# A change to a kernel

A Trainium2 kernel in raw Bass. Each change is traced through the code before it is run; then its result is given, and at the end why.

## The inputs

From the reference program:

~~~python
D_MODEL = 2048
BATCH = 1
SEQ = 256
DEPTH = 2
CHUNK = 64
Q_BLOCK = 128
NORM_EPS = 1e-6
A_HEADS = 8
A_HEAD_DIM = 128
IDX_HEADS = 16
IDX_DIM = 64
TOPK_MAX = 256
POOL_WINDOWS = (2, 4, 8, 16)
POOL_GROUP = 256
POOL_WIDTH = POOL_GROUP * len(POOL_WINDOWS)
C_HEADS = 8
Q_LORA = 512
KV_LORA = 256
QK_NOPE = 128
QK_ROPE = 64
V_HEAD = 128
ROPE_THETA = 10000.0
LRU_WIDTH = 1024
LRU_BLOCKS = 8
LRU_CONV = 4
LRU_C = 8.0
D_FF = 4096
FFN_CONV = 3
A_WIDTH = A_HEADS * A_HEAD_DIM
AB_IN = 3 * A_WIDTH + IDX_HEADS * IDX_DIM + IDX_DIM + IDX_HEADS + POOL_WIDTH
AB_OUT = A_WIDTH + POOL_WIDTH
CD_IN = Q_LORA + KV_LORA + QK_ROPE + 2 * LRU_WIDTH
CD_OUT = C_HEADS * V_HEAD + LRU_WIDTH
N_EVEN = (DEPTH + 1) // 2
N_ODD = DEPTH // 2
D_MIX = D_MODEL
N_GROUPS = 4
GROUP_W = D_MIX // N_GROUPS
HEAD_DIM = 128
N_HEADS = GROUP_W // HEAD_DIM
DIFF_QK_DIM = HEAD_DIM // 2
MOBA_BLOCK = 256
MOBA_TOPK = 3
MOBA_Q_CHUNK = 64
GLA_DK = HEAD_DIM // 2
GLA_DV = HEAD_DIM
GLA_RANK = 16
def setup_inputs(seed=0):
    out = dict(first_inputs(seed))
    for name, value in second_inputs(seed + 1).items():
        if name != "x":
            out[name + "_2"] = value
    return out
def setup_inputs(seed=0):
    import zlib
    import numpy as np
    out = dict(_drawn_inputs(seed))
    spreads = {}
    factors = {'q_norm_g': 4.454,
     'kv_norm_g': 3.309,
     'lru_ba': 5.176,
     'norm_g_2': 4.965,
     'fox_fb_2': 64.0,
     'diff_lam_2': 8.0,
     'diff_norm_g_2': 8.0,
     'gla_ba_2': 7.293,
     'gla_norm_g_2': 8.0,
     'final_norm_g_2': 7.681}
    for name, (base, spread) in spreads.items():
        noise = np.random.default_rng([zlib.crc32(name.encode()), seed]).standard_normal(out[name].shape)
        drawn = base * np.exp(spread * noise) if base else spread * noise
        out[name] = jnp.asarray(drawn.astype(out[name].dtype))
    for name, factor in factors.items():
        out[name] = (out[name] * factor).astype(out[name].dtype)
    return out
~~~

## The kernel

This version passes the check below. Parts that the changes do not touch are left out, as marked.

~~~python
import concourse.bass as bass
from concourse import mybir
from contextlib import ExitStack
import numpy as np
P = 128
T = 256
KT = 16
D_MODEL = KT * P
UB = 8
RAW = 4
SPLIT = 4
BANKS = 4
# ... lines 13 to 25 left out
    at, out = 0, {}
# ... lines 27 to 49 left out
        self.post_norm = post_norm
# ... lines 51 to 54 left out
        self.last_heads = last_heads
        self.hybrid = hybrid
        self.last_gate = last_gate
        self.finish = finish
def program(nc, xT, pos, w, vec, tab, out, n_units):
# ... lines 60 to 62 left out
    with ctx:
# ... lines 64 to 69 left out
        H = sb("H", [P, 2, KT, T], f32r)
        HHI, HLO = H[:, 0], H[:, 1]
        with nc.sbuf_tensor("MR", [P, KT, T], f32r) as MR:
            pass
        M = sb("M", [P, KT, T])
# ... lines 75 to 81 left out
        RS = sb("RS", [P, T])
        BANK = [ctx.enter_context(nc.psum_tensor(f"BANK{b}", [P, 512], f32)) for b in range(8)]
        sems = {}
        def sem(name):
            if name not in sems:
                sems[name] = ctx.enter_context(nc.semaphore(name))
            return sems[name]
        def vcol(name, c):
            return V[:, bass.ds(c + VO[name], 1)]
        def tcol(name, n, at=0):
            return TB[:, TO[name] + at:TO[name] + at + n]
        ident, ones = tcol("ident", P), tcol("ones", P)
        def step_no(counts, name, n=1):
            counts[name] = counts.get(name, 0) + n
            return counts[name]
# ... lines 97 to 107 left out
        RUN_LRU = Run(16, UB, "f", "LRU", "part")
# ... lines 109 to 194 left out
        def head_small(what, h, at, n=1):
# ... lines 196 to 202 left out
        def small(at, n=1):
# ... lines 204 to 211 left out
        def short_wait(eng, c, r, u0, m):
            if r.ends_unit(m):
                eng.wait_ge(sem("unit_used"), u0 + (r.last(m) + 1) * r.blocks // UB)
# ... lines 215 to 234 left out
        GATES = (("gla", 0, 4), ("fox", 0, 4), ("diff", 0, 4), ("moba", 0, 2), ("moba", 2, 4))
# ... lines 236 to 245 left out
        def lru_halves(k):
            return BIGR[:, CD_A + k, :], BIGR[:, CD_YG + k, :]
# ... lines 248 to 266 left out
        def tick(c):
            if c.get("side"):
                next(c["side"], None)
        def drain_side(c):
            for _ in c["side"]:
                pass
            c["side"] = None
# ... lines 274 to 300 left out
            for m in range(full * BANKS, r.n):
                step(m // BANKS, m % BANKS)
        first = sum(r.n for r in (RUN_INDEX, RUN_U, RUN_Q, POOL_RUN, RUN_K, RUN_V, RUN_POOLED, RUN_HEADS))
# ... lines 304 to 313 stand in the diff
            for _ in parts:
                pass
        def begin(c, units, outputs):
            at = c.get("unit", 0), c.get("output", 0)
            c["unit"], c["output"] = at[0] + units, at[1] + outputs
# ... lines 319 to 323 left out
        def _(sp):
            for u in range(RAW):
                sp.dma_start(RING[u][:, :], w[u]).then_inc(sem(f"loaded{u}"), 16)
            with sp.Fori(1, n_units // RAW) as i:
                for s in range(RAW):
                    sp.wait_ge(sem("lo_done"), i * RAW + s - (RAW - 1))
                    sp.dma_start(RING[s][:, :], w[i * RAW + s]).then_inc(sem(f"loaded{s}"), 16)
            for u in range(n_units // RAW * RAW, n_units):
                sp.wait_ge(sem("lo_done"), u - (RAW - 1))
                sp.dma_start(RING[u % RAW][:, :], w[u]).then_inc(sem(f"loaded{u % RAW}"), 16)
            sp.wait_ge(sem("lo_done"), n_units)
            for part, (k, n) in enumerate(FINAL):
                sp.wait_ge(sem("final"), part + 1)
                sp.dma_start(out[:, k:k + n, :], M[:, k:k + n, :]).then_inc(sem("stored"), 16)
            sp.wait_ge(sem("stored"), 16 * len(FINAL))
        @block.tensor
        def _(pe):
            c = {}
            mm = nc.tensor.matmul
            def product(bank, s, kk, hi, lo, start, stop):
                for n, (wt, x) in enumerate([(WHI, hi), (WHI, lo), (WLO, hi)]):
                    last = mm(bank[:, 0:T], wt[s][:, kk, :], x, start=start and n == 0, stop=stop and n == 2)
                return last
# ... lines 347 to 363 left out
            def occupy(bank, n):
                for _ in range(n):
                    mm(bank[:, 0:T], ident, tcol("ones", T), start=True, stop=True)
            def run_q(r):
                u0, o0 = begin(c, r.units, r.n)
                for quad in range(r.n // 4):
                    pe.wait_ge(sem("bank_free"), o0 + 4 * (quad - 1) if quad else o0 - 2)
                    for k in range(0, r.blocks, 2):
                        at = u0 + quad * r.blocks // 2 + k // 2
                        pe.wait_ge(sem("lo_done"), at + 1)
# ... lines 374 to 376 left out
                        last.then_inc(sem("unit_used"), 1)
                        tick(c)
            def lead(r, u0, o0):
                banks = lead_banks(o0)
                pe.wait_ge(sem("bank_free"), o0)
# ... lines 382 to 385 left out
                for h in range(UB):
                    pe.wait_ge(sem("lo_done"), u0 + h + 1)
                    order = [(kk, o) for kk in (0, 1) for o in range(BANKS)] if h < UB - 1 else \
# ... lines 389 to 400 left out
                    last.then_inc(sem("unit_used"), 1)
# ... lines 402 to 405 left out
                    square_sums((KT - 2, KT - 1))
                else:
                    pe.wait_ge(sem("ones"), 16)
# ... lines 409 to 414 stand in the diff
                for k in tiles:
                    pe.wait_ge(sem("sq_done"), 16 * c["event"] - 15 + k)
# ... lines 417 to 435 stand in the diff
            def columns():
                c["columns"] = False
                pe.wait_ge(sem("rs_done"), c["rs_done"])
                for t in (0, 1):
                    last = mm(BANK[7][:, T + t:T + t + 1], RS[0:1, t * P:(t + 1) * P], ones[0:1, 0:1], start=True, stop=True)
                last.then_inc(sem("rs_turned"), 1)
            def run(r, beside=None, l=0):
# ... lines 443 to 445 left out
                led = BANKS if c.get("lead") else 0
                upo = r.blocks // UB
                src = {"H": lambda k: (HHI[:, k, :], HLO[:, k, :]), "HEADS": lambda k: (HHI[:, k, :], HLO[:, k, :]),
                       "MIXED": mixed, "POOLED": pooled, "LRU": lru_halves,
                       "HID": lambda k: (BIGR[:, k, :], BIGR[:, FF_T + k, :])}[r.src]
                halves = {"H": lambda k: H[:, :, k, :], "MIXED": lambda k: mixed_halves(k),
                          "HID": lambda k: BIGR[:, :, :].rearrange("p (n k) t -> p n k t", n=2)[:, :, k, :]}
                if r.src == "HID":
                    hid = step_no(c, "hid", FF_T) - FF_T
# ... lines 455 to 460 stand in the diff
                            step_v(i, j)
                        return
                    o = i * BANKS + (o0 + j)
                    if r in (RUN_POOLED, RUN_GATES) and isinstance(i, int) and i == 0:
                        pe.wait_ge(sem("bank_free"), o0 - 4 if j < 2 else o0 + 1)
                    elif not isinstance(i, int) or o >= BANKS and not (led and i == 1 and j < BANKS - 1):
                        pe.wait_ge(sem("bank_free"), o - (BANKS - 1))
                    for h in range(upo):
                        at = u0 + j * upo + h
                        pe.wait_ge(sem("lo_done"), i * (BANKS * upo) + (at + 1))
                        for kk in range(UB):
                            k = h * UB + kk
                            if c.get("normed") is not None and isinstance(i, int) and i == 0 and j == 0:
                                pe.wait_ge(sem("normed_lo"), c["normed"] + k + 1)
                            if r.src == "HID" and isinstance(i, int) and i == 0 and j == 0:
                                pe.wait_ge(sem("hid_lo"), hid + k + 1)
                            if r.src == "MIXED" and isinstance(i, int) and i == 0 and j == 0 and k in MIXED_STARTS:
# ... lines 478 to 487 stand in the diff
                            if r.wide:
                                last = product_wide(BANK[(o0 + j) % BANKS], at % SPLIT, kk, halves[r.src](k), src(k)[0], *ends)
                            else:
                                last = product(BANK[(o0 + j) % BANKS], at % SPLIT, kk, *src(k), *ends)
                        last.then_inc(sem("unit_used"), 1)
# ... lines 493 to 501 left out
                def step_v(i, j):
                    o = i * BANKS + (o0 + j)
                    if not isinstance(i, int) or o >= BANKS:
                        pe.wait_ge(sem("bank_free"), o - (BANKS - 1))
                    for h in range(2 * upo):
                        at = u0 + (j - 1) * upo + h
                        pe.wait_ge(sem("lo_done"), i * (BANKS * upo) + (at + 1))
# ... lines 509 to 512 left out
                        last.then_inc(sem("unit_used"), 1)
# ... lines 514 to 517 left out
            def short(r, ready=None):
                u0, o0 = begin(c, r.n * r.blocks // UB, r.n)
                for m in range(1, r.n, 2) if r.form == "v" else range(r.n):
                    pe.wait_ge(sem("bank_free"), o0 + m - (BANKS - 1))
                    if r.form == "v":
                        b0 = (m - 1) * r.blocks
                        if b0 % UB == 0:
                            pe.wait_ge(sem("lo_done"), u0 + b0 // UB + 1)
# ... lines 526 to 528 left out
                    else:
                        for k in range(r.blocks):
                            b = m * r.blocks + k
                            if b % UB == 0:
                                pe.wait_ge(sem("lo_done"), u0 + b // UB + 1)
# ... lines 534 to 537 left out
                    if r.ends_unit(m):
                        last.then_inc(sem("unit_used"), 1)
# ... lines 540 to 548 left out
            def post_norm(name, l, pre, pl):
                sums_by_token()
                new_tiles()
                c["lead"], c["columns"] = True, pre == "norm2"
# ... lines 553 to 555 left out
                pe.wait_ge(sem("bank_free"), o0)
# ... lines 557 to 582 left out
            def mla_norm():
                for n in (4, 2):
                    for k in range(n):
                        pe.wait_ge(sem("squared"), step_no(c, "squared"))
                        mm(BANK[7][:, 0:T], ones, TM[:, k, :], start=k == 0, stop=k == n - 1).then_inc(sem("summed"), 1)
# ... lines 588 to 591 left out
                pe.wait_ge(sem("bank_free"), o0 + RUN_C.n)
                yield from rope(MLA_ROPE[:1])
                yield from rest(5)
                pe.wait_ge(sem("bank_free"), o0 + RUN_C.n + RUN_X.n + Q_RUN.n)
# ... lines 596 to 601 left out
            def queries():
                pe.wait_ge(sem("bank_free"), c["output"] - (BANKS - 1))
# ... lines 604 to 641 left out
                pe.wait_ge(sem("bank_free"), o0 + 5)
# ... lines 643 to 677 left out
                pe.wait_ge(sem("bank_free"), v0 + 8)
# ... lines 679 to 687 left out
            def heads(kind, l, p0, v0):
# ... lines 689 to 691 left out
                pe.wait_ge(sem("bank_free"), p0)
# ... lines 693 to 702 left out
                for k in range(a.n + 2):
# ... lines 704 to 706 left out
                            pe.wait_ge(sem("bank_free"), v0 + h)
# ... lines 708 to 715 left out
                    if k < a.n:
                        if h0 + k >= 1:
                            pe.wait_ge(sem("p_masked"), h0 + k)
                        for t in (0, 1):
                            for j in range(a.sets):
                                parts = a.operands(k, t, j)
# ... lines 722 to 742 left out
            def hybrid(l):
                o0 = c["output"]
                c["side"] = together(
                    later(10, gla_levels(l, o0)), later(40, log_gates(l)),
# ... lines 747 to 752 stand in the diff
                first_norm=first_norm, run=run, index=index, windows=nothing,
                pool=lambda: (pe.wait_ge(sem("pooled"), 1), short(POOL_RUN)), attend=attend,
# ... lines 755 to 761 stand in the diff
            A = nc.scalar.activation
            def high(at, i, per):
                if isinstance(i, int) and i * per + at >= n_units:
                    return
                act.wait_ge(sem(f"loaded{at % RAW}"), i * (per * 16 // RAW) + 16 * (at // RAW + 1))
                if least(i) * per + at >= SPLIT:
                    act.wait_ge(sem("unit_used"), i * per + (at - (SPLIT - 1)))
                A(WHI[at % SPLIT][:, :, :], RING[at % RAW][:, :].rearrange("p (k n) -> p k n", k=UB), ACT.Copy)\
# ... lines 770 to 776 stand in the diff
            def halve(k, name, l):
                A(HHI[:, k, :], X[:, k, :], ACT.Identity, scale=vcol(name, KT * l + k)).then_inc(sem("normed_hi"), 1)
            def first_norm():
                for quarter in range(4):
# ... lines 781 to 784 left out
                    if quarter == 1:
                        act.dma_start(TB[:, :TO["chunk"]], tab[:, :TO["chunk"]]).then_inc(sem("ones"), 16)
# ... lines 787 to 790 left out
            def scale():
                if c.get("scale"):
                    root(RS[:, :])
                    c["scale"] = None
# ... lines 795 to 801 stand in the diff
                        high(at, 0, 0)
                    for k in (2 * p, 2 * p + 1):
                        if u0:
                            act.wait_ge(sem("x_new"), x0 + k + 1)
                        elif k % 4 == 0:
# ... lines 807 to 815 left out
                    if p >= 2:
                        high(u0 + SPLIT + p - 2, 0, 0)
                        tick(c)
                for k in (KT - 2, KT - 1):
                    square(k, X[:, k, :], taken, e)
                high(u0 + SPLIT + 6, 0, 0)
                tick(c)
# ... lines 823 to 834 stand in the diff
                    p0 = c.get("pairs", 0)
                    c["pairs"] = p0 + r.n // 2
                led = BANKS if c.get("lead") else 0
# ... lines 838 to 843 stand in the diff
                    bank = BANK[(o0 + j) % BANKS]
                    taps_led = led and r.kind == "ffn" and isinstance(i, int) and (i, j) == (1, 0)
                    ends = r.tail and isinstance(i, int) and i * BANKS + j == r.n - 1
# ... lines 847 to 857 left out
                    if r.kind == "part" or r.kind == "v" and j % 2 or r.kind == "q" and j == 3:
                        act.wait_ge(sem("unit_used"), i * per + (u0 + (j + 1) * upo))
                    if r.kind == "part":
                        A(M[:, i * BANKS + j, :], bank[:, 0:T], ACT.Copy).then_inc(sem("bank_free"), 1)
# ... lines 862 to 865 left out
                                .then_inc(sem("bank_free"), 1)
                    elif r.kind == "q" and j == 3:
                        for t, b in enumerate(quad_banks(o0, i)):
                            A(tokens(r.dst, r.n)[:, t, i * 4 * P:(i + 1) * 4 * P], b[:, :], ACT.Identity,
                              scale=small(RS_COL + t))\
# ... lines 871 to 877 stand in the diff
                        if r.kind == "add" and r.last:
                            A(M[:, k, :], X[:, k, :], ACT.Identity, scale=vcol("final", k)).then_inc(sem("gained"), 1)
                        elif r.kind == "add":
                            halve(k, "norm2", 1)
                    if r.kind == "ffn":
# ... lines 883 to 909 left out
            def short(r, leave=None, early=False):
                u0, o0 = begin(c, r.n * r.blocks // UB, r.n)
                for m in range(r.n):
# ... lines 913 to 920 left out
                        leave(m, BANK[(o0 + m) % BANKS])
                    if m == r.last(m) and r.ends_unit(m):
                        high(u0 + SPLIT + ((m + 1) * r.blocks // UB - 1), 0, 0)
# ... lines 924 to 932 stand in the diff
            def scores(o0):
                act.wait_ge(sem("bank_free"), o0)
                act.dma_start(BIG[64:128, AB_KI + 1, :], BIG[0:64, AB_MISC, :]).then_inc(sem("keys_moved"), 16)
# ... lines 936 to 945 left out
            def pool():
                o0 = c["output"]
                def leave(m, bank):
                    act.wait_ge(sem("bank_free"), o0 + m + 1)
                    A(BIGR[:, AB_U + m, :], M[:, 8 + m, :], ACT.Copy).then_inc(sem("pool_hi"), 1)
                short(POOL_RUN, leave)
            def constants():
# ... lines 953 to 955 left out
                A(small(SM + 8, 8), small(SM, 8), ACT.Exp, scale=-1.0).then_inc(sem("lru_exp"), 1)
# ... lines 957 to 960 left out
            def mla_norm(o0):
                n0 = 0
                for n, width in ((4, 512), (2, 256)):
                    act.wait_ge(sem("bank_free"), o0 + n0 + n)
# ... lines 965 to 971 left out
                    for k in range(n):
                        act.wait_ge(sem("normed"), step_no(c, "normed"))
                        A(BIGR[:, CD_NHI + n0 + k, :], TM[:, 4 + k, :], ACT.Copy).then_inc(sem("normed_hi"), 1)
                        yield
                    n0 += n
            def conv():
                for n in range(8):
                    act.wait_ge(sem("conv_done"), n + 1)
                    A(BIGR[:, CD_XL + n, :], M[:, n, :], ACT.Copy).then_inc(sem("conv_hi"), 1)
                    if n % 2:
                        yield from rest(4)
            def queries():
                copy_to = lambda at: lambda m, bank: A(big(at + m), bank[:, 0:T], ACT.Copy).then_inc(sem("bank_free"), 1)
# ... lines 985 to 988 left out
                      .then_inc(sem("bank_free"), 1))
# ... lines 990 to 998 left out
            def states():
                act.wait_ge(sem("lru_scale"), 1)
                for f, to in ((ACT.Exp, lambda n: big(CD_A + n)), (ACT.Tanh, lambda n: M[:, 8 + n, :])):
                    for n in range(8):
                        A(to(n), big(CD_GR + n), f, scale=small(LRU_C + n)).then_inc(sem("lru_a"), 1)
# ... lines 1004 to 1006 left out
                for half in (0, 4):
                    act.wait_ge(sem("lru_m2"), half // 4 + 1)
                    m2 = BIG[:, CD_GR + half:CD_GR + half + 4, :]
                    A(m2, m2, ACT.Sqrt, scale=-1.0).then_inc(sem("lru_mult"), 1)
# ... lines 1011 to 1013 left out
                    act.wait_ge(sem("bank_free"), o0 + N)
# ... lines 1015 to 1022 left out
            def hi(n, N, done):
                act.wait_ge(sem("lru_out"), done)
                A(BIGR[:, CD_A + n:CD_A + N, :], BIG[:, CD_GR + n:CD_GR + N, :], ACT.Copy).then_inc(sem("lru_hi"), 1)
            def mixer_cd():
                o0 = c["output"]
                y0 = o0 + RUN_C.n + RUN_X.n + Q_RUN.n + KN_RUN.n + KV_RUN.n + LRU_RUN.n
                free = c["unit"] + sum(r.units for r in (RUN_C, RUN_X, RUN_Y)) + 12
# ... lines 1030 to 1036 stand in the diff
                    square(m, M[:, m, :], "sq_added", e)
                short(LAST_HEADS, leave, early=True)
            def log_gates(l):
                act.wait_ge(sem("forget_abs"), l + 1)
                A(TM[32:36, 1, :], TM[32:36, 1, :], ACT.Exp, scale=-1.0).then_inc(sem("forget_exp"), 1)
# ... lines 1042 to 1055 left out
            def gla_levels(l, o0):
                q = BIG[:, Z_GQ:Z_GQ + 2, :]
                act.wait_ge(sem("bank_free"), o0 + 5)
                A(q, q, ACT.Copy, scale=64 ** -0.5).then_inc(sem("gla_scaled"), 1)
                yield
                act.wait_ge(sem("decay_abs"), l + 1)
                A(TM[:, 6:8, :], TM[:, 6:8, :], ACT.Exp, scale=-1.0).then_inc(sem("decay_exp"), 1)
# ... lines 1063 to 1077 left out
            def heads(kind, l, free=0):
# ... lines 1079 to 1081 left out
                for k in range(a.n + (3 if a.split else 1)):
                    if a.split and k >= 3:
                        act.wait_ge(sem("p_head_taken"), h0 + k - 2)
                        if k == 3:
                            act.wait_ge(sem("unit_used"), free)
                        A(HHI[:, k - 3, :], a.out(k - 3), ACT.Copy).then_inc(sem("p_head_hi"), 1)
# ... lines 1088 to 1097 left out
                    if 1 <= k <= a.n:
# ... lines 1099 to 1102 left out
                        A(turned_flat(h), BANK[6][:, 0:3 * P], ACT.Copy).then_inc(sem("p_turned_out"), 1)
# ... lines 1104 to 1107 left out
            def swap(l, n, o0):
                kind, at = TURNS[n]
                act.wait_ge(sem("bank_free"), o0 + at + 4)
                if n or l:
                    act.wait_ge(sem("roped"), len(MLA_ROPE) + 16 * l + 4 * n)
                for src, dst, rows in TURN_ROWS[kind]:
                    act.dma_start(SWAPPED[dst:dst + rows], BIG[src:src + rows, at:at + 4, :]).then_inc(sem("swapped"), 16)
                yield
            def gate(n, l, g0):
                act.wait_ge(sem("bank_free"), g0 + 4 * GROUPS.index(GATES[n][0]) + GATES[n][2])
# ... lines 1118 to 1122 left out
                A(BIGR[:, gate_out(n), :], z, ACT.Copy).then_inc(sem("mixed_hi"), 1)
                yield
            def hybrid(l):
                o0 = c["output"]
                c["gates"] = o0 + 45
                c["side"] = together(
# ... lines 1129 to 1132 left out
                    *(later(at, gate(n, l, o0 + 45)) for n, at in enumerate(GATE_AT)))
            def last_gate(l):
                drain_side(c)
                whole(gate(len(GATES) - 1, l, c["gates"]))
            schedule(Engine(
# ... lines 1138 to 1144 stand in the diff
            v = nc.vector
            TT, TS, STT = v.tensor_tensor, v.tensor_scalar, v.scalar_tensor_tensor
            def then(ins):
                ins.then_inc(sem("dve_step"), 1)
                dve.wait_ge(sem("dve_step"), step_no(c, "dve_step"))
            def low(at, i, per):
# ... lines 1151 to 1153 left out
                TT(WLO[at % SPLIT][:, :, :], RING[at % RAW][:, :].rearrange("p (k n) -> p k n", k=UB),
                   WHI[at % SPLIT][:, :, :].bitcast(f32), ALU.subtract).then_inc(sem("lo_done"), 1)
# ... lines 1156 to 1163 left out
            def mean(width, to):
                dve.wait_ge(sem("summed"), c["summed"])
# ... lines 1166 to 1172 left out
            def scale():
                if c.get("scale"):
                    squares(1)
                    mean(D_MODEL, RS[:, :])
                    dve.wait_ge(sem("root"), step_no(c, "rstd"))
                    v.reciprocal(RS[:, :], TM[:, 11, :]).then_inc(sem("rs_done"), 1)
                    dve.wait_ge(sem("rs_done"), step_no(c, "rs_done"))
                    c["scale"] = None
# ... lines 1181 to 1184 left out
            def lead(r, u0, o0, leave):
                post, (pre, pl) = c["lead"]
                if post:
                    dve.wait_ge(sem("spread"), step_no(c, "spread"))
                for p in range(UB):
                    for at in FIRST_UNITS[p] if u0 == 0 else ():
                        low(at, 0, 0)
                    for k in (2 * p, 2 * p + 1):
                        if post:
# ... lines 1194 to 1198 left out
                            TT(X[:, k, :], X[:, k, :], TM[:, 8 + k % 2, :], ALU.add).then_inc(sem("x_new"), 1)
# ... lines 1200 to 1214 left out
                for j in range(BANKS):
                    if j < BANKS - 1:
                        dve.wait_ge(sem("lead_out"), step_no(c, "lead_out"))
                    else:
                        dve.wait_ge(sem("unit_used"), u0 + UB)
# ... lines 1220 to 1222 left out
            def run(r, beside=None, l=0):
# ... lines 1224 to 1233 left out
                def scaled(i, j, bank):
                    if r.kind == "f":
# ... lines 1236 to 1238 left out
                        TT(at, at if r.wide else bank[:, 0:T], RS[:, :], ALU.mult).then_inc(sem("bank_free"), 1)
# ... lines 1240 to 1243 left out
                    both(y, bank).then_inc(sem("bank_free"), 1)
# ... lines 1245 to 1250 left out
                def step(i, j):
# ... lines 1252 to 1266 left out
                    if r.kind in ("f", "add", "ffn", "m"):
                        dve.wait_ge(sem("unit_used"), i * per + (u0 + (j + 1) * upo))
                    if r.src == "HEADS":
                        m = M[:, i * BANKS + j, :]
                        TT(m, m, bank[:, 0:T], ALU.add).then_inc(sem("bank_free"), 1)
                    if r.src == "HID":
                        both(M[:, i * BANKS + j, :], bank).then_inc(sem("bank_free"), 1)
                    if r.kind == "add":
                        x = X[:, i * BANKS + j, :]
                        if r.wide:
                            TT(x, x, bank[:, 0:T], ALU.add).then_inc(sem("half_added"), 1)
                            dve.wait_ge(sem("half_added"), i * BANKS + (a0 + j + 1))
                            TT(x, x, bank[:, T:2 * T], ALU.add).then_inc(sem("bank_free"), 1)
                        else:
                            TT(x, x, bank[:, 0:T], ALU.add).then_inc(sem("bank_free"), 1)
# ... lines 1282 to 1295 left out
                led = BANKS if c.get("lead") else 0
# ... lines 1297 to 1310 left out
            def short(r, leave=None):
                u0, o0 = begin(c, r.n * r.blocks // UB, r.n)
                for m in range(r.n):
# ... lines 1314 to 1316 left out
                    elif not r.ends_unit(m):
                        step_no(c, "short_out")
                    if r is LAST_HEADS and m == r.n - 1:
                        c["owed"] = u0 + SPLIT + (r.n * r.blocks // UB - 1)
# ... lines 1321 to 1327 stand in the diff
                dve.wait_ge(sem("root"), step_no(c, "rstd"))
                then(v.reciprocal(small(RECIP_COL, 2), small(ROOT_COL, 2)))
# ... lines 1330 to 1335 stand in the diff
            def scores(o0):
                dve.wait_ge(sem("bank_free"), o0)
                k = BIG[:, AB_MISC, :]
# ... lines 1339 to 1380 left out
                        .then_inc(sem("bank_free"), 1)
                    dve.wait_ge(sem("bank_free"), o0 + m + 1)
# ... lines 1383 to 1452 left out
                    dve.wait_ge(sem("bank_free"), o0 + n + 2)
# ... lines 1454 to 1469 left out
            def lru():
                o0 = c["output"]
                def leave(m, bank):
                    if m >= 8:
                        dve.wait_ge(sem("bank_free"), o0 + m + 1)
                        TT(M[:, m - 8, :], M[:, m - 8, :], TM[:, m % 4, :], ALU.mult).then_inc(sem("lru_in"), 1)
# ... lines 1476 to 1507 left out
            def gated(n, N, done):
                dve.wait_ge(sem("lru_gelu"), done)
                h = BIG[:, CD_GR + n:CD_GR + N, :]
                TT(h, h, BIG[:, CD_YG + n:CD_YG + N, :], ALU.mult).then_inc(sem("lru_out"), 1)
            def low_half(n, N, done):
                dve.wait_ge(sem("lru_hi"), done)
                TT(BIGR[:, CD_YG + n:CD_YG + N, :], BIG[:, CD_GR + n:CD_GR + N, :],
                   BIGR[:, CD_A + n:CD_A + N, :].bitcast(f32), ALU.subtract).then_inc(sem("lru_lo"), N - n)
            def rope(tiles):
                for n, (k, rot, cos, sin) in enumerate(tiles):
                    g = step_no(c, "rope")
                    dve.wait_ge(sem("rope_done"), g)
                    TT(TM[:, 10 + n % 2, :], BANK[5][:, 0:T], sin, ALU.mult).then_inc(sem("rope_read"), 1)
# ... lines 1521 to 1550 left out
                TT(M[:, m, :], M[:, m, :], bank[:, 0:T], ALU.add).then_inc(sem("bank_free"), 1)
# ... lines 1552 to 1560 left out
                v.tensor_tensor_scan(e, TB[rows, TO["ones"]:TO["ones"] + T], x, 0.0, ALU.mult, ALU.add)\
# ... lines 1562 to 1602 left out
            def gla_levels(l):
# ... lines 1604 to 1614 left out
                    last = v.tensor_tensor_scan(CUM[:, i, :], tcol("ones", T), TM[:, 4 + i, :], 0.0, ALU.mult, ALU.add)
# ... lines 1616 to 1621 left out
                for n, B in enumerate(LEVELS):
                    if n:
                        dve.wait_ge(sem("level_ready"), n0 + n)
                    if B:
# ... lines 1626 to 1629 left out
                        TT(e[:, 1], ref, even, ALU.subtract).then_inc(sem("decays"), 1)
# ... lines 1631 to 1733 left out
            def gate(n, l):
                done = len(GATES) * l + n + 1
                z, x = BIG[:, gate_z(n), :], BIG[:, gate_out(n), :]
                dve.wait_ge(sem("silu"), done)
# ... lines 1738 to 1742 left out
                dve.wait_ge(sem("mixed_hi"), done)
# ... lines 1744 to 1746 left out
            def hybrid(l):
                c["side"] = together(
                    later(10, gla_levels(l)), later(36, log_gates(l)),
                    *(later(at, turn(l, n)) for n, at in enumerate((47, 56, 63, 71))),
                    later(62, heads("fox", l)), later(77, gla_heads(l)), later(80, heads("diff", l)),
                    later(104, heads("moba", l)), later(105, diff_norm(l)),
                    *(later(at + 1, gate(n, l)) for n, at in enumerate(GATE_AT)))
            def last_gate(l):
# ... lines 1755 to 1764 stand in the diff
                run=run, index=index, windows=lambda: None, pool=pool, attend=attend, attended=lambda: drain_side(c),
                post_norm=post_norm, mixer_cd=mixer_cd, queries=queries, lru=lru,
                first_heads=lambda: short(FIRST_HEADS, add_partial), last_heads=lambda: short(LAST_HEADS, add_partial),
                hybrid=hybrid, last_gate=last_gate, finish=finish))
        @block.gpsimd
        def _(pool):
# ... lines 1771 to 1775 left out
            def run(r, beside=None, l=0):
# ... lines 1777 to 1780 left out
                if r.kind == "ffn":
# ... lines 1782 to 1784 left out
                    def scaled(i, j):
                        y = TM[:, 8 + j, :]
                        pool.wait_ge(sem("bank_free"), i * BANKS + (o0 + j + 1))
                        g.tensor_tensor(y, y, RS[:, :], ALU.mult).then_inc(sem("y_scaled"), 1)
                    def gate(i, k):
                        done = i * 2 + (p0 + k + 1)
                        pool.wait_ge(sem("gelu_done"), done)
                        a = TM[:, 6 + k % 2, :]
                        g.tensor_tensor(a, TM[:, 4 + k % 2, :], TM[:, 2 * (k % 2) + 1, :], ALU.mult).then_inc(sem("gated"), 1)
                        pool.wait_ge(sem("gated"), done)
                        g.tensor_copy(BIGR[:, i * 2 + k, :], a).then_inc(sem("hid_hi"), 1)
                        pool.wait_ge(sem("hid_hi"), done)
# ... lines 1797 to 1804 left out
                    gate(0, 0)
                    groups(pool, c, r, step, led=BANKS)
                    gate(r.n // BANKS, -1)
# ... lines 1808 to 1819 stand in the diff
                pool.wait_ge(sem("bank_free"), RUN_INDEX.n + RUN_U.n)
                for gr in range(4):
                    u = BIG[:, AB_U + 2 * gr:AB_U + 2 * gr + 2, :]
                    src = u
                    for lev in range(gr + 1):
# ... lines 1825 to 1828 left out
                        src = dst
# ... lines 1830 to 1840 left out
            def hybrid(l):
# ... lines 1842 to 1850 left out
                g.tensor_copy(M[64:128, 12:16, :], k[64:128]).then_inc(sem("keys_halved"), 1)
            nothing = lambda *a, **k: None
            schedule(Engine(
                first_norm=sums, run=run, index=nothing, windows=windows, pool=nothing, attend=nothing, attended=nothing,
                post_norm=nothing, mixer_cd=nothing, queries=nothing, lru=nothing, first_heads=nothing,
                last_heads=sums, hybrid=hybrid, last_gate=nothing, finish=nothing))
def columns(a):
    return np.ascontiguousarray(a.reshape(-1, P).T)
def stream(a):
    K, N = a.shape
    b = a.reshape(K // P, P, N // P, P).transpose(2, 0, 1, 3).reshape(-1, UB, P, P)
    return b.transpose(0, 2, 1, 3).reshape(-1, P, UB * P)
# ... lines 1863 to 1870 left out
def stream_led(a):
    return np.concatenate([stream_quads(a[:, :4 * P]), stream(a[:, 4 * P:])])
def turn(half, dim):
    r = np.zeros((P, P), np.float32)
    for at in range(0, P, dim):
# ... lines 1876 to 1883 left out
    for at in range(0, P, dim):
# ... lines 1885 to 1911 left out
    def rows(a, at=0):
# ... lines 1913 to 1929 left out
def weights(i):
    parts = []
# ... lines 1932 to 1937 left out
    def ffn(l):
        up = i["ffn_up"][l].reshape(D_MODEL, 2, FF_T, P).transpose(0, 2, 1, 3).reshape(D_MODEL, 2 * FF_T * P)
        return [stream_led(up), stream(i["ffn_down"][l])]
    parts += [stream(i["ab_w_out"][0][1024:]), stream(i["ab_w_out"][0][:1024])] + ffn(0)
    cq, ckv, kr, x, y = np.split(i["cd_w_in"][0], np.cumsum([512, 256, 64, 1024]), 1)
    parts += [stream_led(np.concatenate([cq, ckv, kr, kr], 1)), stream(x)]
    up = i["w_q_up"][0].reshape(512, 8, 192)
    parts += [stream(np.concatenate([up[:, :, :P].reshape(512, 1024), up[:, :, P:].reshape(512, 512)], 1))]
    up = i["w_kv_up"][0].reshape(256, 8, 256)
# ... lines 1947 to 1953 stand in the diff
        first = np.concatenate([pad(np.concatenate([ga, ga, ff], 1), P), gq, gk, fq, fk, dq, dk, mq, mk], 1)
        parts += [stream(first) if l else stream_led(first)]
        parts += [stream_quads(np.concatenate([fv, gv, dv, mv], 1))]
        out = i["w_out_2"][l]
        parts += [stream(a) for a in (gg, fg, dg, mg, np.concatenate([out[1536:], out[:1536]]))]
# ... lines 1959 to 1974 left out
~~~

## The check

Each version is built for the chip and then run in the instruction-level simulator with its race detector on. The run must end, and the outputs must be finite and agree with the reference within bounds. A version can fail by a data race, a semaphore race, a deadlock, NaN or inf, wrong values, a read of memory that it has not written, or a refusal by the build. The simulator fills memory that was never written with NaN and refuses most reads of bytes that still belong to an earlier tile.

## Change 1, to the kernel above

~~~diff
--- before.py
+++ after.py
@@ -304,10 +304,15 @@
         second = sum(r.n for r in (*FFN[0], RUN_C, RUN_X, Q_RUN, KN_RUN, KV_RUN, LRU_RUN, RUN_Y, RUN_LRU, FIRST_HEADS, LAST_HEADS))
         UP_OUTPUTS = first, first + second
         SUMMED_ADDED = (0, 1, 3, 5, 7, 9, 10)
+        ADDED = (15, 15, 15, 13, 15, 15, 15)
+        def added_until(n):
+            return sum(ADDED[:n])
         FIRST_UNITS = ((0,), (1, 2), (3,)) + ((),) * 5
         FINAL = ((0, 4), (4, 4), (8, 4), (12, 2), (14, 2))
         def lead_banks(o0):
             return [BANK[4], BANK[5], BANK[6], BANK[(o0 + 3) % BANKS]]
+        def lru_banks(o0):
+            return [BANK[(o0 + o) % BANKS] for o in range(BANKS)]
         def quad_banks(o0, quad):
             return [BANK[(o0 + 2 * (quad % 2) + t) % BANKS] for t in (0, 1)]
         def whole(parts):
@@ -409,6 +414,22 @@
                     sums()
                 step_no(c, "rs_done")
                 c["normed"] = None
+            def lead_lru(u0, o0):
+                banks = lru_banks(o0)
+                pe.wait_ge(sem("bank_free"), o0)
+                for h in range(4):
+                    pe.wait_ge(sem("lo_done"), u0 + h + 1)
+                    order = [(kk, o) for kk in (0, 1) for o in range(BANKS)] if h < 3 else \
+                            [(kk, o) for o in range(BANKS) for kk in (0, 1)]
+                    for kk, o in order:
+                        k = 2 * h + kk
+                        if o == 0:
+                            pe.wait_ge(sem("lru_lo"), k + 1)
+                        last = product(banks[o], (u0 + h) % SPLIT, 4 * kk + o, *lru_halves(k), k == 0, k == UB - 1)
+                        if k == UB - 1 and o < BANKS - 1:
+                            last.then_inc(sem("lru_lead_out"), 1)
+                    last.then_inc(sem("unit_used"), 1)
+                    tick(c)
             def square_sums(tiles):
                 if tiles[0] == 0:
                     step_no(c, "event")
@@ -417,19 +438,23 @@
                     last = mm(BANK[7][:, 0:T], ones, TM[:, k % 4, :], start=k == 0, stop=k == KT - 1)
                     last.then_inc(sem("sq_read" if k < KT - 1 else "summed"), 1)
             def sums():
-                pe.wait_ge(sem("sq_added"), 15 * step_no(c, "added"))
+                pe.wait_ge(sem("sq_added"), added_until(step_no(c, "added")))
                 mm(BANK[7][:, 0:T], ones, TM[:, 4, :], start=True, stop=False)
                 pe.wait_ge(sem("sq_done"), 16 * step_no(c, "event"))
                 mm(BANK[7][:, 0:T], ones, TM[:, 3, :], start=False, stop=True).then_inc(sem("summed"), 1)
             def sums_by_token():
                 at = lambda t: BANK[7][:, T + t:T + t + 1]
                 tokens_of = lambda tile, t: TM[:, tile, t * P:(t + 1) * P]
-                pe.wait_ge(sem("sq_added"), 15 * step_no(c, "added"))
-                mm(at(0), tokens_of(4, 0), ones[:, 0:1], start=True, stop=False)
-                pe.wait_ge(sem("sq_done"), 16 * step_no(c, "event"))
-                mm(at(0), tokens_of(3, 0), ones[:, 0:1], start=False, stop=True)
-                mm(at(1), tokens_of(4, 1), ones[:, 0:1], start=True, stop=False)
-                mm(at(1), tokens_of(3, 1), ones[:, 0:1], start=False, stop=True).then_inc(sem("summed"), 1)
+                n = step_no(c, "added")
+                pe.wait_ge(sem("sq_added"), added_until(n))
+                done = 16 * step_no(c, "event")
+                for t in (0, 1):
+                    mm(at(t), tokens_of(4, t), ones[:, 0:1], start=t == 0, stop=False)
+                for k in range(ADDED[n - 1], 16):
+                    pe.wait_ge(sem("sq_done"), done - 15 + k)
+                    for t in (0, 1):
+                        last = mm(at(t), tokens_of(k % 4, t), ones[:, 0:1], start=False, stop=k == 15 and t == 1)
+                last.then_inc(sem("summed"), 1)
             def spread(bank):
                 pe.wait_ge(sem("diagonal"), step_no(c, "diagonal"))
                 mm(bank[:, 0:T], ones, TM[:, 11, :], start=True, stop=True).then_inc(sem("spread"), 1)
@@ -455,6 +480,9 @@
                 if led:
                     c["lead"] = False
                     lead(r, u0, o0)
+                if r is RUN_LRU:
+                    lead_lru(u0, o0)
+                    led = BANKS
                 def step(i, j):
                     if r.form == "v":
                         if j % 2:
@@ -478,10 +506,6 @@
                                 pe.wait_ge(sem("mixed_lo"), step_no(c, "mixed"))
                             if r.src == "POOLED" and isinstance(i, int) and i == 0 and j == 0:
                                 pe.wait_ge(sem("pool_lo"), k + 1)
-                            if r.src == "LRU" and isinstance(i, int) and i == 0 and j == 0:
-                                if k == 0:
-                                    occupy(BANK[o0 % BANKS], 7)
-                                pe.wait_ge(sem("lru_lo"), k + 1)
                             if r.src == "HEADS" and isinstance(i, int) and i == 0 and j == 0:
                                 pe.wait_ge(sem("p_head_lo"), k + 1)
                             ends = k == 0, k == r.blocks - 1
@@ -747,6 +771,9 @@
                     later(62, heads("fox", l, o0 + 13, o0 + 33)), later(76, gla_heads(l, o0 + 29)),
                     later(80, heads("diff", l, o0 + 21, o0 + 41)), later(104, heads("moba", l, o0 + 29, o0 + 45)),
                     later(105, head_norm(M[:, 4:8, :], (BANK[5], BANK[5]))))
+            def finish():
+                sums_by_token()
+                spread(BANK[c["output"] % BANKS])
             nothing = lambda *a, **k: None
             head_ready = lambda at: lambda k: pe.wait_ge(sem("p_head_lo"), HEADS_AB + at + k + 1)
             schedule(Engine(
@@ -755,7 +782,7 @@
                 attended=lambda: drain_side(c), post_norm=post_norm, mixer_cd=mixer_cd, queries=queries, lru=lru,
                 first_heads=lambda: short(FIRST_HEADS, head_ready(0)),
                 last_heads=lambda: short(LAST_HEADS, head_ready(4)),
-                hybrid=hybrid, last_gate=lambda l: drain_side(c), finish=sums))
+                hybrid=hybrid, last_gate=lambda l: drain_side(c), finish=finish))
         @block.scalar
         def _(act):
             c = {}
@@ -770,7 +797,7 @@
                     .then_inc(sem("hi_done"), 1)
             def square(k, x, taken, n):
                 if k >= 4:
-                    act.wait_ge(sem(taken), 15 * n + (k - 3))
+                    act.wait_ge(sem(taken), n + (k - 3))
                 A(TM[:, k % 4, :], x, ACT.Square).then_inc(sem("sq_done"), 1)
             def table_of_roots():
                 A(small(ROOT_1), ones[:, 0:1], ACT.Sqrt)
@@ -795,7 +822,7 @@
             def lead(r, u0):
                 name, l = c["lead"]
                 taken = "sq_read" if u0 else "sq_added"
-                e = step_no(c, "lead_event" if u0 else "added") - 1
+                e = 15 * (step_no(c, "lead_event") - 1) if u0 else added_until(step_no(c, "added") - 1)
                 x0 = step_no(c, "x_new", KT) - KT if u0 else 0
                 for p in range(UB):
                     for at in FIRST_UNITS[p] if u0 == 0 else ():
@@ -823,12 +850,24 @@
                 scale()
                 high(u0 + SPLIT + 7, 0, 0)
                 tick(c)
+            def lead_lru(u0, o0):
+                for h in range(3):
+                    high(u0 + SPLIT + h, 0, 0)
+                    tick(c)
+                for o, bank in enumerate(lru_banks(o0)):
+                    if o < BANKS - 1:
+                        act.wait_ge(sem("lru_lead_out"), o + 1)
+                    else:
+                        act.wait_ge(sem("unit_used"), u0 + 4)
+                    A(M[:, o, :], bank[:, 0:T], ACT.Copy).then_inc(sem("bank_free"), 1)
+                high(u0 + SPLIT + 3, 0, 0)
+                tick(c)
             def run(r, beside=None, l=0):
                 u0, o0 = begin(c, r.units, r.n)
                 upo = r.blocks // UB
                 per = BANKS * upo
                 if r.kind in ("m", "add"):
-                    e = step_no(c, "added") - 1
+                    e = added_until(step_no(c, "added") - 1)
                     if r.kind == "m" or r.last:
                         table_of_roots()
                 if r.kind == "ffn":
@@ -838,6 +877,9 @@
                 if led:
                     lead(r, u0)
                     c["lead"] = None
+                if r is RUN_LRU:
+                    led = BANKS
+                    lead_lru(u0, o0)
                 if r.kind == "q":
                     act.wait_ge(sem("rs_columns"), step_no(c, "rs_columns"))
                 def step(i, j):
@@ -871,7 +913,7 @@
                                 .then_inc(sem("bank_free"), 2)
                     elif r.kind in ("m", "add"):
                         if not isinstance(i, int) or i:
-                            act.wait_ge(sem("sq_added"), i * BANKS + (15 * e + j - 3))
+                            act.wait_ge(sem("sq_added"), i * BANKS + (e + j - 3))
                         act.wait_ge(sem("bank_free"), i * BANKS + (o0 + j + 1))
                         k = i * BANKS + j
                         A(TM[:, j, :], (M if r.kind == "m" else X)[:, k, :], ACT.Square).then_inc(sem("sq_done"), 1)
@@ -924,9 +966,11 @@
                         tick(c)
                     if early and m < r.n - 1:
                         leave(m, BANK[(o0 + m) % BANKS])
-            def post_norm(name, l, pre, pl):
+            def root_by_token():
                 act.wait_ge(sem("mean_sq"), step_no(c, "rstd"))
                 A(small(ROOT_COL, 2), small(MEAN_COL, 2), ACT.Sqrt).then_inc(sem("root"), 1)
+            def post_norm(name, l, pre, pl):
+                root_by_token()
                 c["lead"], c["scale"] = (pre, pl), True
             def index():
                 c["side"] = later(1, scores(c["output"]))
@@ -1030,7 +1074,7 @@
                 c["side"] = together(later(7, constants()), later(10, mla_norm(o0)), later(23, conv()), later(42, states()),
                                      later(51, lru_out(y0)), later(58, heads("mla", 0, free)))
             def last_heads():
-                e, o0 = step_no(c, "added") - 1, c["output"]
+                e, o0 = added_until(step_no(c, "added") - 1), c["output"]
                 table_of_roots()
                 def leave(m, bank):
                     act.wait_ge(sem("bank_free"), o0 + m + 1)
@@ -1138,7 +1182,7 @@
                 first_norm=first_norm, run=run, index=index,
                 windows=lambda: None, pool=pool, attend=attend, attended=lambda: drain_side(c), post_norm=post_norm,
                 mixer_cd=mixer_cd, queries=queries, lru=lru, first_heads=lambda: short(FIRST_HEADS),
-                last_heads=last_heads, hybrid=hybrid, last_gate=last_gate, finish=scale))
+                last_heads=last_heads, hybrid=hybrid, last_gate=last_gate, finish=root_by_token))
         @block.vector
         def _(dve):
             c = {}
@@ -1321,7 +1365,7 @@
                     elif m == r.last(m) and r.ends_unit(m):
                         low(u0 + SPLIT + ((m + 1) * r.blocks // UB - 1), 0, 0)
                         tick(c)
-            def post_norm(name, l, pre, pl):
+            def factors_by_token():
                 squares(1)
                 dve.wait_ge(sem("summed"), c["summed"])
                 TS(small(MEAN_COL, 2), BANK[7][:, T:T + 2], 1.0 / D_MODEL, EPS, ALU.mult, ALU.add).then_inc(sem("mean_sq"), 1)
@@ -1330,6 +1374,8 @@
                 TT(TM[:, 11, :].rearrange("p (a t) -> p a t", a=2), ident.rearrange("p (a t) -> p a t", a=1).broadcast_to([P, 2, P]),
                    small(RECIP_COL, 2).rearrange("p (a t) -> p a t", t=1).broadcast_to([P, 2, P]), ALU.mult)\
                     .then_inc(sem("diagonal"), 1)
+            def post_norm(name, l, pre, pl):
+                factors_by_token()
                 c["lead"], c["scale"], c["columns"] = ((name, l), (pre, pl)), True, pre == "norm2"
             def index():
                 c["side"] = scores(c["output"])
@@ -1755,10 +1801,12 @@
                 drain_side(c)
                 whole(gate(len(GATES) - 1, l))
             def finish():
-                scale()
+                factors_by_token()
                 dve.wait_ge(sem("gained"), KT)
+                dve.wait_ge(sem("spread"), step_no(c, "spread"))
+                rs = BANK[c["output"] % BANKS][:, 0:T].rearrange("p (a t) -> p a t", a=1)
                 for k, n in FINAL:
-                    TT(M[:, k:k + n, :], M[:, k:k + n, :], RS[:, :].rearrange("p (a t) -> p a t", a=1).broadcast_to([P, n, T]),
+                    TT(M[:, k:k + n, :], M[:, k:k + n, :], rs.broadcast_to([P, n, T]),
                        ALU.mult).then_inc(sem("final"), 1)
             schedule(Engine(
                 first_norm=first_norm,
@@ -1808,12 +1856,12 @@
             def sums():
                 n = step_no(c, "added") - 1
                 done = 16 * SUMMED_ADDED[n]
-                for k in range(15):
+                for k in range(ADDED[n]):
                     pool.wait_ge(sem("sq_done"), done + k + 1)
                     if k == 0:
                         g.tensor_copy(TM[:, 4, :], TM[:, 0, :]).then_inc(sem("sq_added"), 1)
                     else:
-                        pool.wait_ge(sem("sq_added"), 15 * n + k)
+                        pool.wait_ge(sem("sq_added"), added_until(n) + k)
                         g.tensor_tensor(TM[:, 4, :], TM[:, 4, :], TM[:, k % 4, :], ALU.add).then_inc(sem("sq_added"), 1)
             def windows():
                 pool.wait_ge(sem("tables"), 16)
@@ -1947,7 +1995,7 @@
     parts += [stream(up[:, :, :P].reshape(256, 1024)), stream_pairs(up[:, :, P:].reshape(256, 1024))]
     parts += [i[n][0].transpose(1, 0, 2).reshape(1, P, UB * P) for n in ("lru_wa", "lru_wx")] + [stream(y)]
     out = i["cd_w_out"][0]
-    parts += [stream(a) for a in (out[1024:], out[:512], out[512:1024])] + ffn(1)
+    parts += [stream_led(out[1024:]), stream(out[:512]), stream(out[512:1024])] + ffn(1)
     for l in (0, 1):
         (fq, fk, fv, ff, fg, dq, dk, dv, dg, mq, mk, mv, mg, gq, gk, gv, ga, gg) = np.split(
             i["w_in_2"][l], np.cumsum([512, 512, 512, 4] + [512] * 9 + [256, 256, 512, 16]), 1)
~~~

### Trace

1. The diff in order.
- Helpers: `ADDED`, `added_until`, and `lru_banks`, which returns the four banks of the main rotation.
- PE: new `lead_lru` (waits `lru_lo`, increments `lru_lead_out` and `unit_used`); sums wait `added_until`; `sums_by_token` interleaves two columns of BANK[7]; `run` calls `lead_lru` and sets `led = BANKS`; `occupy` and the old `lru_lo` wait go; `finish` uses `sums_by_token` and `spread`.
- ACT: `square`, `lead`, `run` and `last_heads` use a count base; new `lead_lru` copies into M; `root_by_token` is split out.
- DVE: `factors_by_token` is split out; `finish` reads the spread factors from PSUM.
- Pool: `sums` adds `ADDED[n]` tiles.
- Host: `out[1024:]` is packed by `stream_led`.

2. Does the count base hold at the 13-tile event? `SUMMED_ADDED[3]` is 5. Pool's fourth sum starts with `added_until(3)` = 45 and ends at 58. PE takes n = 4 and waits `added_until(4)` = 58. Its later loop covers k = 13, 14, 15, with done = 96 and waits of 94, 95 and 96. The squares for those tiles are increments 80+14, 80+15 and 80+16, which match. Slots 1, 2 and 3 hold them. For events with 15 added tiles only k = 15 remains, in slot 3 at `done`, as before.

3. Can ACT overwrite a square too early there? Tile 13 goes to slot 1 and waits 45+10, so tile 9 is already added. Tile 14 waits 45+11 and tile 15 waits 45+12; each releases the slot's former tile. Tile 12 waits 45+9 and reuses tile 8's slot. In `run`, `i * BANKS + (e + j - 3)` is the old expression with its base replaced. The lead events keep 15 reads each through `15 * (... - 1)`. Counts close.

4. Do the interleaved columns in BANK[7] accumulate properly? t = 0 has `start=True`, which the Trainium skill's PSUM page says clears the bits of the whole 2 KiB bank on the written quadrants. t = 1 has `start=False` on a different column whose bit is therefore clear, so it overwrites. Later matmuls have no start and add in both columns. Disjoint columns make this the allowed form. The final increment follows both columns' last product.

5. Is the weight packing consistent? The LRU matrix has 8 k-tiles and 16 outputs. Its first four outputs give 32 blocks, or 4 units, and the other 12 give 12 units: 16 in total, equal to the old count. PE reads block `4 * kk + o` of unit h with k = 2h + kk. The body of `stream_quads` is left out; the size agrees with two k-tiles by four outputs per unit.

6. Can the new lead deadlock? PE unit h = 0 needs `lru_lo` 2, h = 1 needs 4, h = 2 needs 6 and h = 3 needs 8. Formerly the first unit alone needed 8. ACT's `high(u0+4)` waits `unit_used` u0+1, now a weaker demand. ACT issues highs u0+4, u0+5, u0+6, then four copies, then high u0+7. PE's first three leads give `lru_lead_out` 1, 2, 3; the fourth copy waits `unit_used` u0+4. No printed line closes a cycle.

7. Which banks does the lead fill, and who frees them? PE enters with `bank_free` at o0. Output o goes to `BANK[(o0 + o) % 4]`. ACT reads each by `A(M[:, o, :], bank[:, 0:T], ACT.Copy).then_inc(sem("bank_free"), 1)`, raising the count to o0+1 through o0+4.

8. What does PE wait for before writing those banks again? After the lead, `led = BANKS` skips group 0, and group 1 starts. For j = 0, o = 4 + o0 and the bank is `BANK[o0 % 4]`, the bank of lead output 0. The guard is `elif not isinstance(i, int) or o >= BANKS and not (led and i == 1 and j < BANKS - 1)`. With led = 4, i = 1 and j = 0, 1 or 2 the bracket is true, its negation is false, and no `bank_free` wait is issued. Only j = 3 waits, for o0+4. For ordinary leads the omission is supported by `lead_banks`: the first three results lie in banks 4, 5 and 6, so three main banks hold no lead result. For the LRU lead they are full. The diff leaves this guard alone.
The body of `groups` is left out. The guard and `taps_led` both test a Python i equal to 1 for led runs, which indicates that the first led group is static.

9. Does another wait order it? At j = 0 PE waits `lo_done` u0+5. DVE produces it after `high(u0 + SPLIT + 0)`, which ACT issues before any of its four copies. At j = 1 and j = 2 the needed highs are u0+5 and u0+6, also before the copies. Only high u0+7 follows them, and it serves j = 3. The `lru_lo` waits are monotone and already met; `lru_lead_out` runs from PE to ACT. The DVE low halves do not read these copies. The side generators are partly left out, but a tick comes only after a unit, so none sits before j = 0's matmul beyond the lead's last tick. Nothing printed makes PE wait for ACT's copies of outputs 0, 1 and 2. A `start=True` product can meet the ACT read of the same bank and quadrants; the Trainium skill's PSUM page calls for a semaphore by bank × quadrant there.

10. Remaining place, `finish`: PE waits `diagonal`, which DVE issues after its last adds out of the main banks, so the spread bank is free. DVE waits `gained` 16 and `spread`, then multiplies with one PSUM and one SBUF input, which is legal. This part holds.

11. Weighing: counts, packing, token sums and the finish close. The reuse of `BANK[o0 % 4]` without `bank_free` after the LRU lead is unordered on every schedule by the printed lines. Values could still be right if ACT is quick, but the race detector looks at order. The forecast is a data race between the PE write at group 1 and ACT's copy.

Verdict before the run: it fails with a data race (chance of passing: 7 in 100).

### Result

The version failed with a data race.

~~~text
PsumBankConflict: PSUM bank conflict (core 0): PE WRITE(BANK0) and the earlier Activation READ(BANK0) both use PSUM bank 0, partitions 0-31, and nothing orders them: the earlier instruction is Activation instruction #802 and engine PE is only synchronized with Activation instructions through #800.
Prior Instruction I-17297 : ACT Activation wait:S[lru_lead_out]>=1 out=[dt.float32@M_set:[[4096, 128], [1, 256]]] in=[dt.float32@BANK0_set:[[512, 128], [1, 256]], 0, 1, 0] func=ActivationFunctionType.Copy  update:S[bank_free]++1
Current Instruction I-6173 :  PE Matmult wait:S[lo_done]>=371 out=[dt.float32@BANK0_set:[[512, 128], [1, 256]]] in=[dt.float32r@BIGR_set+2048:[[16384, 128], [1, 256]], dt.float32r@WHI2_set:[[1024, 128], [1, 128]]] start_tensor_calc=True stop_tensor_calc=False tile_size=(128, 128) tile_position=(0, 0) 
~~~

## Trying a fix

Step 8 found this fault: `Matmult wait:S[lo_done]>=371` is a group 1 write to BANK0, issued without a `bank_free` wait, while Activation #802, waiting `lru_lead_out` >= 1, reads BANK0. PE is synchronized with Activation only through #800. The exemption must not cover `RUN_LRU`.

~~~diff
--- before.py
+++ after.py
@@ -492,5 +492,5 @@
                     if r in (RUN_POOLED, RUN_GATES) and isinstance(i, int) and i == 0:
                         pe.wait_ge(sem("bank_free"), o0 - 4 if j < 2 else o0 + 1)
-                    elif not isinstance(i, int) or o >= BANKS and not (led and i == 1 and j < BANKS - 1):
+                    elif not isinstance(i, int) or o >= BANKS and not (led and r is not RUN_LRU and i == 1 and j < BANKS - 1):
                         pe.wait_ge(sem("bank_free"), o - (BANKS - 1))
                     for h in range(upo):
~~~

In group 1 of `RUN_LRU`, PE now waits for `bank_free` o0+j+1, the increment of ACT's copy j out of the same bank. That copy needs only `lru_lead_out` or the fourth lead `unit_used`, both already issued by PE, so no cycle forms. No count moves. The remaining risk is a fault hidden behind this one: the left-out packing, the 13-tile sum in `sums_by_token`, or the PSUM factors in `finish`. Their printed arithmetic closes, so passing is likely. Chance of passing: 86 in 100.

The patched version passed the check.

The run confirms that the three restored waits end the conflict and build no deadlock; the patched version was not run on a chip. The patch cures the fault and keeps the whole change, giving up only group 1's head start over the copies. "That copy needs only `lru_lead_out`" is too narrow: in ACT's order it also follows `high(u0 + SPLIT + h, 0, 0)` for h = 0, 1 and 2, with their `loaded` and `unit_used` waits.

## Why change 1 failed

The rule that decides the case, from the Trainium skill's PSUM page, is that two engines on one bank × quadrant need a semaphore between them. Before the change `RUN_LRU` had no lead, so the guard on `led` gave its group 1 every `bank_free` wait. On a chip the same missing order permits `PSUM_COLLISION`, wrong reads, or an overwrite before the copy; not run there.

The trace in hindsight. The forecast was right. Step 8 decided it, by comparing the banks of the LRU lead with `lead_banks` against the guard; step 9 closed the other possible order through `lo_done`. The recounts agree: `added_until(3)` = 45, `added_until(4)` = 58, waits 94 to 96, and group 1 units u0+4 to u0+7.

Step 5 rested on the left-out body of `stream_quads`, step 8 on that of `groups`, and step 9 partly on left-out side generators. The message settles j = 0. The patched version keeps the packing, token sums and `finish`, which settles those for the simulator.

To carry over. When a run gains a lead that skips its first group, compare the banks this lead fills with those assumed by every guard on `led`, and check that the first reuse of each bank is ordered after its reader, by a wait of its own or by a chain of waits that already exists.
